# A change to a kernel

A Trainium2 kernel in Tile. Each change is traced through the code before it is run; then its result is given, and at the end why.

## The inputs

From the reference program:

~~~python
D_MODEL = 1024
BATCH = 1
SEQ = 512
DEPTH = 1
MIX_WIDTH = D_MODEL
S5_WIDTH = D_MODEL // 4
S5_GROUP_DIM = 16
S5_GROUPS = S5_WIDTH // S5_GROUP_DIM
S5_STATE = 64
SSD_INNER = MIX_WIDTH - S5_WIDTH
SSD_HEAD_DIM = 64
SSD_HEADS = SSD_INNER // SSD_HEAD_DIM
SSD_GROUPS = 4
SSD_HPG = SSD_HEADS // SSD_GROUPS
SSD_STATE = 128
SSD_CONV = 4
SSD_CHUNK = 128
SSD_CONV_DIM = SSD_INNER + 2 * SSD_GROUPS * SSD_STATE
IN_COLS = S5_WIDTH + SSD_INNER + SSD_CONV_DIM + SSD_HEADS
MEM_LEN = 256
XA_HEADS = 4
XA_HEAD_DIM = D_MODEL // XA_HEADS
D_FF = 256 * ((8 * D_MODEL // 3 + 255) // 256)
FFN_CONV = 3
NORM_EPS = 1e-6
CHUNK = 64
Q_BLOCK = 128
MIX_WIDTH_2 = D_MODEL
HG_WIDTH = MIX_WIDTH_2 // 2
HG_HEADS = 4
HG_DK = HG_WIDTH // HG_HEADS
FOX_WIDTH = MIX_WIDTH_2 - HG_WIDTH
FOX_HEADS = 8
FOX_DH = FOX_WIDTH // FOX_HEADS
IN_COLS_2 = 4 * HG_WIDTH + 3 * FOX_WIDTH + FOX_HEADS
N_EXPERT_GROUPS = 4
EXPERTS_PER_GROUP = 4
N_EXPERTS = N_EXPERT_GROUPS * EXPERTS_PER_GROUP
def setup_inputs(seed=0):
    out = dict(first_inputs(seed))
    for name, value in second_inputs(seed + 1).items():
        if name != "x":
            out[name + "_2"] = value
    return out
def setup_inputs(seed=0):
    import zlib
    import numpy as np
    out = dict(_drawn_inputs(seed))
    spreads = {}
    factors = {'s5_lambda_re': 8.0,
     's5_b_re': 3.371,
     's5_b_im': 2.96,
     's5_c_re': 4.027,
     's5_c_im': 2.936,
     'ssd_d': 3.092,
     'xa_norm_w': 6.327,
     'mem_norm_w': 5.215,
     'ffn_norm_w': 2.782,
     'ffn_conv_b': 4.276,
     'hg_norm_2': 4.115,
     'fox_norm_2': 3.467,
     'ffn_norm_2': 2.912,
     'b_group_2': 2.969,
     'b_expert_2': 6.669,
     'final_norm_2': 2.729}
    for name, (base, spread) in spreads.items():
        noise = np.random.default_rng([zlib.crc32(name.encode()), seed]).standard_normal(out[name].shape)
        drawn = base * np.exp(spread * noise) if base else spread * noise
        out[name] = __import__('jax').numpy.asarray(drawn.astype(out[name].dtype))
    for name, factor in factors.items():
        out[name] = (out[name] * factor).astype(out[name].dtype)
    return out
~~~

## The kernel

This version passes the check below. Parts that the changes do not touch are left out, as marked.

~~~python
import math
from contextlib import ExitStack
import concourse.bass as bass
import concourse.tile as tile
from concourse import mybir
F32 = mybir.dt.float32
F32R = mybir.dt.float32r
BF16 = mybir.dt.bfloat16
I32 = mybir.dt.int32
U32 = mybir.dt.uint32
AF = mybir.ActivationFunctionType
OP = mybir.AluOpType
# ... lines 13 to 15 left out
P = 128
T = 512
NT = 4
D = 1024
KD = 8
EPS = 1e-6
NEG = -1e30
def dap(t, off, dims):
    return bass.AP(tensor=t.tensor, offset=t.offset + off, ap=dims)
class Split:
    def __init__(s, hi, lo):
        s.hi, s.lo = hi, lo
class Back:
    def __init__(s):
        s.q = []
    def add(s, gen):
        s.q.append(gen)
    def adv(s, n):
        for _ in range(n):
            if not s.q:
                return
            try:
                next(s.q[0])
            except StopIteration:
                s.q.pop(0)
    def drain(s):
        while s.q:
            s.adv(1)
class Kern:
    def __init__(s, ctx, tc, A, out, dbg=None):
        s.ctx, s.tc, s.nc, s.A, s.out = ctx, tc, tc.nc, A, out
# ... lines 47 to 51 left out
    def pool(s, name, bufs=1, side=None, space=None, ctx=None):
        kw = {}
        if space is not None:
            kw["space"] = space
        if side is not None:
            kw["side"] = side
        return (ctx or s.ctx).enter_context(s.tc.tile_pool(name=name, bufs=bufs, **kw))
    def consts(s):
# ... lines 60 to 64 left out
        s.ident = c.tile([P, P], F32, name="ident")
        nc.vector.tensor_scalar(s.ident, jp, 0.0, None, op0=OP.is_equal)
# ... lines 67 to 77 left out
        nc.vector.tensor_scalar(s.neg_gt, jp, 0.0, NEG, op0=OP.is_gt, op1=OP.mult)
    def bcast(s, pool, src, off, n, name):
# ... lines 80 to 94 stand in the diff
        n = kk * cols
        hv = hi[:, :n].rearrange("p (k c) -> p k c", k=kk)
        lv = lo[:, :n].rearrange("p (k c) -> p k c", k=kk)
# ... lines 98 to 105 stand in the diff
        mm(ps, a.hi[asl], b.lo[bsl], start=False, stop=False)
        mm(ps, a.lo[asl], b.hi[bsl], start=False, stop=last)
    def rstd(s, ss, n, width, pool):
        nc = s.nc
        v = pool.tile([P, n], F32, name="rs_v")
        nc.vector.tensor_scalar(v, ss, 1.0 / width, EPS, op0=OP.mult, op1=OP.add)
# ... lines 112 to 125 left out
    def put_split(s, ps, hi, lo):
        s.nc.scalar.activation(hi, ps, AF.Copy)
        s.nc.vector.tensor_sub(lo, ps, hi.bitcast(F32))
    def transposes(s, src, k0, nk, dst, tt, dk=None):
        nc = s.nc
        dk = k0 if dk is None else dk
        ps = s.ptr.tile([P, 512], F32, name="tr")
# ... lines 133 to 135 left out
        sl = (slice(None), slice(dk, dk + nk), slice(tt * P, (tt + 1) * P))
        if isinstance(dst, Split):
            s.put_split(pv, dst.hi[sl], dst.lo[sl])
        else:
            nc.vector.tensor_copy(dst[sl], pv)
    def norm_T(s, x, gain, dst, tt):
# ... lines 142 to 144 left out
        for k0 in (0, 4):
            s.transposes(h, k0, 4, dst, tt)
    def new_hT(s, pool, name="hT", n=KD):
# ... lines 148 to 193 stand in the diff
            return pool.tile([P] + shape, F32, name=nm)
        y = t("sp_y")
        nc.scalar.activation(y, ax, AF.Exp, scale=-1.0)
# ... lines 197 to 211 left out
    def s5_params(s, pc, po):
        nc, A = s.nc, s.A
# ... lines 214 to 216 left out
        ld = pc.tile([8, 2], F32, name="s5_ld")
# ... lines 218 to 230 left out
        ps = s.ptr.tile([P, 512], F32, name="tr")
# ... lines 232 to 327 left out
        pg = pc.tile([P, 2, 8, 8], F32, name="s5_pg")
# ... lines 329 to 347 left out
        kk = pc.tile([P, 16, P], F32, name="s5_kk", tag="s5_B8")
# ... lines 349 to 375 left out
        xt = pc.tile([P, 8, 16, 8], F32, name="s5_xt")
# ... lines 377 to 392 left out
                ps = s.ptr.tile([P, 512], F32, name="tr")
# ... lines 394 to 417 left out
        nc, A = s.nc, s.A
        V = nc.vector
        ud = s.s5ud
        U = pu.tile([P, 16, 64], F32, name="s5_U")
# ... lines 422 to 437 left out
        t1 = pu.tile([P, 2, 8, 8], F32, name="s5_t1")
# ... lines 439 to 518 left out
        nc, A = s.nc, s.A
# ... lines 520 to 535 left out
        ps = s.psm.tile([P, 512], F32, name="sm")
# ... lines 537 to 540 left out
        cs = pd.tile([P, 2, 4, 12], F32, name="ssd_cs")
# ... lines 542 to 553 left out
        ps = s.psm.tile([P, 512], F32, name="sm")
        L = pl.tile([P, 3, P], F32, name="ssd_L", bufs=3)
        sl = slice(c * P, (c + 1) * P)
# ... lines 557 to 567 left out
    def ssd_main(s, pl, zs, mixT):
# ... lines 569 to 571 left out
        for c in range(4):
# ... lines 573 to 578 left out
                pt = s.ptr.tile([P, 512], F32, name="tr")
# ... lines 580 to 612 left out
            if c < 3:
                nx = pl.tile([P, 12, 64], F32, name="ssd_S", bufs=2)
                for half in range(2):
                    hs = slice(half * 6, half * 6 + 6)
# ... lines 617 to 638 left out
    def rows_T(s, pool, specs, name):
# ... lines 640 to 642 left out
        for src, off, k in specs:
            nc.gpsimd.dma_start(r[n:n + k, :], dap(src, off, [[P, k], [1, P]]))
            n += k
        ps = s.ptr.tile([P, 512], F32, name="tr")
        nc.tensor.transpose(ps[:, :n], r[:n, :], s.ident[:n, :n])
        cols = pool.tile([P, n], F32, name=name)
        nc.vector.tensor_copy(cols, ps[:, :n])
        return cols
    def mixer1(s):
        nc, A = s.nc, s.A
        V = nc.vector
        LD = 2828
# ... lines 655 to 657 left out
        hT = s.new_hT(s.hA)
        with ExitStack() as xc:
            xp = s.pool("x1", ctx=xc, side="right")
            x = xp.tile([P, NT, D], F32, name="x")
            for tt in range(NT):
                nc.sync.dma_start(x[:, tt], dap(A["x"], tt * P * D, [[D, P], [1, D]]))
            g = s.bcast(s.gain, A["mix_norm_w"], 0, D, "gain")
            s.cols1 = s.rows_T(s.cp, [(A["ssd_conv_w"], 0, 56), (A["ssd_conv_b"], 0, 14), (A["s5_d"], 0, 2),
# ... lines 666 to 672 stand in the diff
        pc = s.pool("s5c", ctx=pc_ctx, side="right")
        s.uT = po.tile([P, 2, 512], F32, name="uT")
        s.s5ud = s.dram.tile([256, 512], F32, name="s5_ud")
        def ev_u(m, ps):
            uP = s.tmp.tile([P, 512], F32, name="uP", tag="h")
            nc.scalar.activation(uP.rearrange("p (b a) -> p a b", b=8),
# ... lines 679 to 686 stand in the diff
                s.mm3(psd[:, tt * 12:tt * 12 + 12], hT, (slice(None), k, slice(tt * P, tt * P + P)),
                      wdt, (slice(None), k), k == 0, k == KD - 1)
        pd = s.pool("ssdd", ctx=ctx)
        for _ in s.ssd_dt(pd, psd[:, :48].rearrange("p (a b) -> p a b", a=4)):
            pass
        bg.add(s.s5_params(pc, po))
# ... lines 693 to 695 left out
        def conv(j, ps, dst):
            y = s.tmp.tile([P, 512], F32, name="cv", tag="h")
            nc.scalar.activation(y, ps, AF.Identity, scale=cw[:, 42 + j:43 + j], bias=cw[:, 56 + j:57 + j])
            for i in (1, 2, 3):
                V.scalar_tensor_tensor(y[:, i:], ps[:, :512 - i], cw[:, (3 - i) * 14 + j:(3 - i) * 14 + j + 1],
                                       y[:, i:], op0=OP.mult, op1=OP.add)
            nc.scalar.activation(dst, y, AF.Silu)
        def ev_bc(j0):
            def f(m, ps):
                j = j0 + m
                conv(j, ps, s.BT[:, j - 6] if j < 10 else s.CT[:, j - 10])
            return f
        def ev_x(j0):
# ... lines 709 to 714 stand in the diff
                nc.scalar.activation(s.xtok[:, :, (j0 + m) * P:(j0 + m + 1) * P],
                                     pt.rearrange("p (c t) -> p c t", c=4), AF.Copy)
            return f
        for j0 in (6, 8, 10, 12, 0, 2, 4):
            if j0 == 0:
                bg.drain()
                pc_ctx.close()
                pu_ctx = ExitStack()
                pu = s.pool("s5u", ctx=pu_ctx, side="right")
                xb2 = s.pool("xbc2", ctx=ctx)
# ... lines 725 to 746 stand in the diff
        po_ctx.close()
        s.kvp = s.pool("kv", ctx=s.kv_ctx, side="right")
        with ExitStack() as c2:
# ... lines 750 to 752 left out
            for _ in s.ssd_main(pl, s.zs, mixT):
# ... lines 754 to 756 left out
        return mixT
    def mem_kv(s, pm):
        nc, A = s.nc, s.A
        g = s.bcast(s.gain, A["mem_norm_w"], 0, D, "gain")
        memT = pm.tile([P, KD, 256], F32, name="memT")
        for tt in range(2):
            x = s.tmp.tile([P, D], F32, name="memx", tag="h")
            nc.sync.dma_start(x, dap(A["mem"], tt * P * D, [[D, P], [1, D]]))
            s.norm_T(x, g, memT, tt)
# ... lines 766 to 772 stand in the diff
                    nc.tensor.matmul(ps[:, :256], w[:, k, m * P:(m + 1) * P], memT[:, k], start=k == 0, stop=k == KD - 1)
                nc.scalar.activation(s.KT[:, 2 * u + m], ps[:, :256], AF.Copy)
# ... lines 775 to 781 stand in the diff
                        nc.tensor.matmul(pss[tt], memT[:, kg, tt * P:tt * P + P], w[:, k], start=kg == 0, stop=kg == 7)
            for tt in range(2):
                nc.scalar.activation(s.Vt[:, tt, half * 512:half * 512 + 512], pss[tt], AF.Copy)
    def xa_head(s, pool, h, q, oT):
        nc = s.nc
        V = nc.vector
        p = pool.tile([P, NT, 256], F32, name="xa_p", bufs=2)
        sm = s.stat.tile([P, NT], F32, name="xa_sum")
        nm = s.stat.tile([P, NT], F32, name="xa_nm")
        sc = 1.0 / 16.0
        for t2 in range(2):
            ps = s.psm.tile([P, 512], F32, name="sm")
            for i in range(2):
                tt = 2 * t2 + i
                for j in range(2):
                    nc.tensor.matmul(ps[:, i * 256:i * 256 + 256], q[:, j, tt * P:tt * P + P], s.KT[:, 2 * h + j],
                                     start=j == 0, stop=j == 1)
            n2 = nm[:, 2 * t2:2 * t2 + 2]
            V.tensor_reduce(n2, ps.rearrange("p (a b) -> p a b", a=2), AX.X, OP.max, negate=True)
            V.tensor_scalar_mul(n2, n2, sc)
            for i in range(2):
                tt = 2 * t2 + i
                nc.scalar.activation(p[:, tt], ps[:, i * 256:i * 256 + 256], AF.Exp, scale=sc, bias=nm[:, tt:tt + 1],
                                     accum_out=sm[:, tt:tt + 1])
            yield
        rs = s.stat.tile([P, NT], F32, name="xa_rs")
        V.reciprocal(rs, sm)
        pT = pool.tile([P, 2, T], F32, name="xa_pT", bufs=2)
        for tt in range(NT):
            V.tensor_scalar_mul(p[:, tt], p[:, tt], rs[:, tt:tt + 1])
        for j in range(2):
            ps = s.ptr.tile([P, 512], F32, name="tr")
            for tt in range(NT):
                nc.tensor.transpose(ps[:, tt * P:tt * P + P], p[:, tt, j * P:(j + 1) * P], s.ident)
            nc.scalar.activation(pT[:, j], ps, AF.Copy)
            yield
        for i in range(2):
            ps = s.psm.tile([P, 512], F32, name="sm")
            for j in range(2):
                nc.tensor.matmul(ps, s.Vt[:, j, h * 256 + i * P:h * 256 + i * P + P], pT[:, j], start=j == 0, stop=j == 1)
            s.put_split(ps, oT.hi[:, 2 * h + i], oT.lo[:, 2 * h + i])
            yield
    def normer(s, gain_src, dst):
        g = s.bcast(s.gain, gain_src, 0, D, "gain")
# ... lines 826 to 843 stand in the diff
        nc, A = s.nc, s.A
        V = nc.vector
        LD, F, NF = 5632, 2816, 22
        c = ExitStack()
        pa = s.pool("act", ctx=c)
        act = pa.tile([P, NF, T], F32, name="act")
        cw = s.cols2
        for j in range(11):
            def ev(i, ps):
                f = 2 * j + i % 2
                if i < 2:
                    y = s.tmp.tile([P, 512], F32, name="cv", tag="h")
                    nc.scalar.activation(y, ps, AF.Identity, scale=cw[:, 44 + f:45 + f], bias=cw[:, 66 + f:67 + f])
                    for d in (1, 2):
                        w = (2 - d) * NF + f
                        V.scalar_tensor_tensor(y[:, d:], ps[:, :512 - d], cw[:, w:w + 1], y[:, d:],
                                               op0=OP.mult, op1=OP.add)
# ... lines 861 to 867 stand in the diff
            g = k // KD
            if (half, g) not in cur:
                n = min(KD, NF - g * KD)
                a = s.new_hT(s.hA if (half + g) % 2 == 0 else s.hB)
                for i in range(n):
                    s.put_split(act[:, g * KD + i], a.hi[:, i], a.lo[:, i])
                cur[half, g] = a
            return cur[half, g]
        g1 = s.bcast(pa, A["final_norm_w"], 0, D, "gain1")
        g2 = s.bcast(s.gain, A["attn_norm_2"], 0, D, "gain")
        hT = []
        def after(tt):
            if not hT:
                hT.append(s.new_hT(s.hA))
            x = s.x[:, tt]
            r = s.row_rstd(x, D)
# ... lines 884 to 905 stand in the diff
        c2 = s.cols2
# ... lines 907 to 927 left out
            s.hg_mask[l] = m
# ... lines 929 to 937 stand in the diff
        k = pt.tile([P, T], F32, name="hg_k", bufs=2)
        nc.scalar.activation(k, f, AF.Copy, scale=-1.0, bias=1.0)
        b = pt.tile([P, T], F32, name="hg_b", bufs=2)
        V.tensor_tensor_scan(b, s.hg_rst, lf, 0.0, OP.mult, OP.add)
        yield
        ps = s.psm.tile([P, 512], F32, name="sm")
        for tt in range(NT):
            sl = slice(tt * P, tt * P + P)
            nc.tensor.matmul(ps[:, sl], k[:, sl], q[:, sl], start=True, stop=True)
        V.tensor_mul(PT[:, h], ps.rearrange("p (a b) -> p a b", a=NT), s.ident[:, None, :].to_broadcast([P, NT, P]))
        yield
        for l in range(6, -1, -1):
            m = 1 << l
            sh = [P, T // (2 * m), m]
            def halves(t):
# ... lines 953 to 965 left out
            for tt in range(NT):
                sl = slice(tt * P, tt * P + P)
# ... lines 968 to 981 left out
        ps = s.ptr.tile([P, 512], F32, name="tr")
        for tt in range(3):
# ... lines 984 to 986 left out
    def hgrn_out(s, pool, PT, kd, qx, el, v, gs, mixT):
# ... lines 988 to 990 left out
        for tt in range(NT):
            sl = slice(tt * P, tt * P + P)
            ps = s.psm.tile([P, 512], F32, name="sm")
            for h in range(4):
                hs = slice(h * P, h * P + P)
# ... lines 996 to 1025 left out
        nc, A = s.nc, s.A
# ... lines 1027 to 1035 left out
        ps = s.psm.tile([P, 512], F32, name="sm")
        for tt in range(NT):
# ... lines 1038 to 1045 left out
        pt = s.ptr.tile([P, 512], F32, name="tr")
# ... lines 1047 to 1052 left out
    def fox_main(s, pool, qa, ka, v, on):
        nc, A = s.nc, s.A
        V = nc.vector
        fn = s.bcast(pool, A["fox_norm_2"], 0, 64, "fox_fn")
        for tt in range(NT):
            n = (tt + 1) * P
            sl = slice(tt * P, tt * P + P)
            po = s.pmm.tile([P, 512], F32, name="mm")
            sm = s.stat.tile([P, 8], F32, name="fox_sm")
            nm = s.stat.tile([P, 8], F32, name="fox_nm")
            for h in range(8):
# ... lines 1064 to 1070 left out
                pt = s.ptr.tile([P, 512], F32, name="tr")
# ... lines 1072 to 1097 left out
    def mixer2(s, hT):
        nc, A = s.nc, s.A
        V = nc.vector
        LD = 3592
# ... lines 1102 to 1107 left out
        pt = s.pool("hgt", ctx=ct, side="right")
        PT = ph.tile([P, 4, NT, P], F32, name="hg_PT")
# ... lines 1110 to 1116 stand in the diff
                h = h0 + i % 2
                if i < 2:
                    t = pt.tile([P, T], F32, name="hg_f", bufs=2)
                    nc.scalar.activation(t, ps, AF.Sigmoid)
                    fq[h] = [t]
                else:
                    t = pt.tile([P, T], F32, name="hg_q", bufs=2)
# ... lines 1124 to 1148 stand in the diff
                    nc.scalar.activation(dst[0:64, 2 * (m0 + i) + j], ps[j * 64:j * 64 + 64], AF.Copy, scale=sc)
            return f
# ... lines 1151 to 1160 stand in the diff
        p2 = s.pool("m2b", ctx=c)
        on = p2.tile([P, NT, 512], F32, name="fox_on")
        vi = p2.tile([P, NT, 512], F32, name="hg_v")
# ... lines 1164 to 1175 stand in the diff
        bg.drain()
        s.dbg("fox_on", on)
        for tt in range(NT):
            s.transposes(on[:, tt], 0, 4, mixT, tt, dk=4)
        ct.close()
        c.close()
        return mixT
    def route_consts(s, pool):
        nc, A = s.nc, s.A
# ... lines 1185 to 1201 left out
    def route(s, pool, lg):
# ... lines 1203 to 1228 left out
        el = t([NT, 4], "el")
# ... lines 1230 to 1248 left out
        ps = s.psm.tile([P, 512], F32, name="sm")
        for tt in range(NT):
# ... lines 1251 to 1254 left out
        for tt in range(NT):
# ... lines 1256 to 1280 left out
    def slots(s, pool, rk, info):
        nc = s.nc
        V = nc.vector
        ps = s.psm.tile([P, 512], F32, name="sm")
        oh = pool.tile([P, NT, P], F32R, name="sl_oh", bufs=2)
        for tt in range(NT):
            V.tensor_scalar(oh[:, tt], s.slot, rk(tt), None, op0=OP.is_equal)
        for tt in range(NT):
# ... lines 1289 to 1293 left out
        ix = pool.tile([P, 1], I32, name="sl_i", bufs=3)
        V.tensor_scalar(ix, v[:, 1:2], big, None, op0=OP.add)
        return oh, v, ix
    def scatter(s, ys, ix):
        return s.nc.gpsimd.indirect_dma_start(out=s.yd[:, :],
                                              out_offset=bass.IndirectOffsetOnAxis(ap=ix[:, 0:1], axis=0),
                                              in_=ys, in_offset=None, bounds_check=2 * T - 1, oob_is_err=False)
    def pick(s, oh, put):
        for k0 in (0, 4):
            ps = s.ptr.tile([P, 512], F32, name="tr")
            for i in range(4):
                cs = slice((k0 + i) * P, (k0 + i + 1) * P)
                n = 0
                for tt in range(NT):
                    for part in (s.xn.hi, s.xn.lo):
                        s.nc.tensor.matmul(ps[:, i * P:(i + 1) * P], part[:, tt, cs], oh[:, tt],
# ... lines 1310 to 1346 stand in the diff
        rv = nc.values_load(s.cmax[0:1, 0:1], min_val=0, max_val=T)
        for b in range(1, 4):
            with tc_if(s.tc, rv > b * P):
                rb = pool.tile([P, NT, 16], F32, name="mo_rk")
                V.tensor_scalar_sub(rb, s.rk, float(b * P))
                with s.tc.For_i(0, 16, 1) as e:
# ... lines 1353 to 1356 left out
                    oh, v, ix = s.slots(pool, lambda tt: r1[:, tt:tt + 1], lambda tt: i1[:, tt])
                    xT = pool.tile([P, KD, P], F32, name="mo_x", tag="ex_xh", bufs=2)
                    s.pick(oh, lambda k0, ps: V.tensor_copy(xT[:, k0:k0 + 4], ps))
                    pss = []
                    for W in (A["w_gate_2"], A["w_up_2"]):
                        ps = s.pmm.tile([P, 512], F32, name="mm")
# ... lines 1363 to 1365 left out
                            w = s.rawp.tile([P, 4, 512], F32, name="raw")
# ... lines 1367 to 1372 left out
                    hT = pool.tile([P, 4, P], F32, name="mo_hT", tag="ex_hh", bufs=2)
                    ps = s.ptr.tile([P, 512], F32, name="tr")
# ... lines 1375 to 1377 left out
                    ys = pool.tile([P, D], F32, name="mo_y", tag="ex_y", bufs=3)
                    We = A["w_down_2"][0, bass.ds(e, 1)].rearrange("o (k p) c -> p (o k) c", p=P)
                    for half in range(2):
                        w = s.rawp.tile([P, 4, 512], F32, name="raw")
                        nc.sync.dma_start(w, We[:, :, half * 512:half * 512 + 512])
                        ps = s.pmm.tile([P, 512], F32, name="mm")
# ... lines 1384 to 1387 left out
    def moe(s, mixT):
        nc, A = s.nc, s.A
# ... lines 1390 to 1393 left out
        for tt in range(NT):
# ... lines 1395 to 1397 left out
        s.xn = Split(pr.tile([P, NT, D], F32R, name="xn_hi"), pr.tile([P, NT, D], F32R, name="xn_lo"))
# ... lines 1399 to 1405 left out
        def after(tt):
            x = s.x[:, tt]
            r = s.row_rstd(x, D)
            h = s.tmp.tile([P, D], F32, name="h", tag="h")
            V.scalar_tensor_tensor(h, x, r, g, op0=OP.mult, op1=OP.mult)
            hT = tp.tile([P, KD, P], F32, name="rt_h")
            for k0 in (0, 4):
                ps = s.ptr.tile([P, 512], F32, name="tr")
                for i in range(4):
                    nc.tensor.transpose(ps[:, i * P:(i + 1) * P], h[:, (k0 + i) * P:(k0 + i + 1) * P], s.ident)
                nc.scalar.activation(hT[:, k0:k0 + 4], ps.rearrange("p (k t) -> p k t", k=4), AF.Copy)
# ... lines 1417 to 1423 stand in the diff
        s.route(pr, lg)
        s.dbg("info", s.info)
        s.dbg("rk", s.rk)
        ct.close()
        s.hAc.close()
        pe = s.pool("ex", ctx=c)
# ... lines 1430 to 1449 stand in the diff
                y = pe.tile([P, D], F32, name="fin_y", tag="ex_y", bufs=3)
                (nc.sync if j else nc.scalar).dma_start(y, s.yd[j * T + tt * P:j * T + (tt + 1) * P, :])
# ... lines 1452 to 1457 left out
            nc.sync.dma_start(dap(s.out, tt * P * D, [[D, P], [1, D]]), o)
# ... lines 1459 to 1461 left out
def build(tc, A, out, dbg=None, upto=99):
    with ExitStack() as ctx:
        s = Kern(ctx, tc, A, out, dbg)
        s.consts()
# ... lines 1466 to 1472 stand in the diff
        s.gain = s.pool("gain", bufs=1)
        s.dram = s.pool("dram", space=DRAM)
        s.pmm = s.pool("pmm", bufs=4, space=PSUM)
# ... lines 1476 to 1480 left out
        mixT = s.mixer1()
        s.dbg("mixT", mixT.hi.bitcast(F32))
# ... lines 1483 to 1485 left out
        s.xd = s.dram.tile([T, D], F32, name="xd")
        s.x = xp.tile([P, NT, D], F32, name="x")
        for tt in range(NT):
# ... lines 1489 to 1495 stand in the diff
        hT = s.ffn(hT)
        s.dbg("x3", s.x)
        x1c.close()
        tmpc.close()
        mixT = s.mixer2(hT)
        s.dbg("mix2", mixT.hi.bitcast(F32))
        s.moe(mixT)
_INS = ["x", "mem", "mix_norm_w", "w_in", "s5_lambda_re", "s5_lambda_im", "s5_log_dt", "s5_b_re", "s5_b_im",
        "s5_c_re", "s5_c_im", "s5_d", "s5_w_glu", "ssd_conv_w", "ssd_conv_b", "ssd_dt_bias", "ssd_a_log", "ssd_d",
        "ssd_norm_w", "w_out", "xa_norm_w", "mem_norm_w", "xa_wq", "xa_wk", "xa_wv", "xa_wo", "ffn_norm_w",
# ... lines 1506 to 1513 left out
    arrays, A = {}, {}
# ... lines 1515 to 1517 left out
        A[name] = nc.dram_tensor(f"in_{name}", a.shape, mybir.dt.from_np(a.dtype), kind="ExternalInput").ap()
# ... lines 1519 to 1523 left out
~~~

## The check

Each version is built for the chip and then run in the instruction-level simulator with its race detector on. The run must end, and the outputs must be finite and agree with the reference within bounds. A version can fail by a data race, a semaphore race, a deadlock, NaN or inf, wrong values, a read of memory that it has not written, or a refusal by the build. The simulator fills memory that was never written with NaN and refuses most reads of bytes that still belong to an earlier tile. Tile gives a tile its slot at its first write; tiles of one tag take their slots in the order in which the code first writes them, while other ready work may be reordered; a deadlock over slots is found when the kernel is built.

## Change 1, to the kernel above

~~~diff
--- before.py
+++ after.py
@@ -80,15 +80,106 @@
         t = pool.tile([P, n], F32, name=name)
         s.nc.scalar.dma_start(t, dap(src, off, [[0, P], [1, n]]))
         return t
+    def plan_units(s):
+        U = []
+        def cols(n, c, ld, native=False):
+            U.append((n, c, ld, KD, 256, native))
+        def tok(n, c, ld, nk=KD, native=False):
+            for k in range(0, nk, 4):
+                U.append((n, k * P * ld + c, ld, min(4, nk - k), 512, native))
+        for c in [0] + [1024 + j * P for j in (6, 8, 10, 12, 0, 2, 4)]:
+            cols("w_in", c, 2828)
+        tok("w_in", 256, 2828)
+        cols("w_in", 768, 2828)
+        for u in range(4):
+            cols("xa_wk", u * 256, D, True)
+        for h in range(2):
+            tok("xa_wv", h * 512, D, native=True)
+        for h in range(2):
+            tok("w_out", h * 512, D)
+        for u in range(4):
+            cols("xa_wq", u * 256, D)
+        for h in range(2):
+            tok("xa_wo", h * 512, D)
+        for j in range(11):
+            cols("ffn_w_up", j * 256, 5632)
+            cols("ffn_w_up", 2816 + j * 256, 5632)
+        for h in range(2):
+            tok("ffn_w_down", h * 512, D, 22)
+        for h in (0, 2):
+            cols("w_in_2", 512 + h * P, 3592)
+            cols("w_in_2", h * P, 3592)
+        for c in (2048, 2304, 2560, 2816):
+            cols("w_in_2", c, 3592)
+        for c in (3072, 1024, 1536):
+            tok("w_in_2", c, 3592)
+        for h in range(2):
+            tok("w_out_2", h * 512, D)
+        for e in range(17):
+            if e < 16:
+                tok("w_gate_2", e * D * 512, 512)
+                tok("w_up_2", e * D * 512, 512)
+            if e:
+                for h in range(2):
+                    tok("w_down_2", (e - 1) * 512 * D + h * 512, D, 4)
+        s.units = U
+        s.u_take = s.u_load = s.u_split = 0
+        s.raw_live = s.hi_live = 0
+        s.held = []
+        s.got = {}
+        s.todo = []
+        s.bg = Back()
+        s.rate = 0
     def ring(s, kind):
         r = s.rings[kind]
         r.append(r.pop(0))
         return r[-1]
-    def load(s, src, off, ld, kk, cols, tag="raw", pool=None):
-        r = s.ring("raw").tile([P, 2048], F32, name=tag)
-        v = r[:, :kk * cols].rearrange("p (k c) -> p k c", k=kk)
-        s.nc.sync.dma_start(v, dap(src, off, [[ld, P], [P * ld, kk], [1, cols]]))
-        return v
+    def fill(s):
+        nr, nh = len(s.rings["raw"]), len(s.rings["hi"])
+        while True:
+            if s.u_load < len(s.units) and s.raw_live < nr:
+                n, off, ld, kk, cols, native = s.units[s.u_load]
+                r = s.ring("raw").tile([P, 2048], F32, name="raw")
+                v = r[:, :kk * cols].rearrange("p (k c) -> p k c", k=kk)
+                s.nc.sync.dma_start(v, dap(s.A[n], off, [[ld, P], [P * ld, kk], [1, cols]]))
+                s.got[s.u_load] = v
+                s.u_load += 1
+                s.raw_live += 1
+            elif s.u_split < s.u_load and s.units[s.u_split][5]:
+                s.u_split += 1
+            elif s.u_split < s.u_load and s.hi_live < nh:
+                n, off, ld, kk, cols, native = s.units[s.u_split]
+                s.got[s.u_split] = s.split(s.got[s.u_split], kk, cols)
+                s.u_split += 1
+                s.raw_live -= 1
+                s.hi_live += 1
+            else:
+                return
+    def wunit(s, n, off, ld, kk, cols, native=False, keep=0):
+        i = s.u_take
+        assert s.units[i] == (n, off, ld, kk, cols, native), (i, s.units[i], n, off)
+        while len(s.held) > keep:
+            if s.units[s.held.pop(0)][5]:
+                s.raw_live -= 1
+            else:
+                s.hi_live -= 1
+        s.held.append(i)
+        s.u_take += 1
+        s.fill()
+        assert s.u_split > i
+        todo, s.todo = s.todo, []
+        for k, f in todo:
+            if k:
+                s.todo.append((k - 1, f))
+            else:
+                f()
+        s.bg.adv(s.rate)
+        return s.got.pop(i)
+    def later(s, f, k=0):
+        s.todo.append((k, f))
+    def flush(s):
+        while s.todo:
+            s.todo.pop(0)[1]()
     def split(s, v, kk, cols):
         hi = s.ring("hi").tile([P, 2048], F32R, name="whi")
         lo = s.ring("lo").tile([P, 2048], F32R, name="wlo")
@@ -98,8 +189,13 @@
         s.nc.scalar.activation(hv, v, AF.Copy)
         s.nc.vector.tensor_sub(lv, v, hv.bitcast(F32))
         return Split(hv, lv)
-    def wunit(s, src, off, ld, kk, cols):
-        return s.split(s.load(src, off, ld, kk, cols), kk, cols)
+    def small(s, src, off, ld, cols):
+        r = s.wsm.tile([P, KD, 12], F32, name="ws_r")[:, :, :cols]
+        s.nc.gpsimd.dma_start(r, dap(src, off, [[ld, P], [P * ld, KD], [1, cols]]))
+        w = Split(s.wsm.tile([P, KD, 12], F32R, name="ws_h")[:, :, :cols],
+                  s.wsm.tile([P, KD, 12], F32R, name="ws_l")[:, :, :cols])
+        s.put_split(r, w.hi, w.lo)
+        return w
     def mm3(s, ps, a, asl, b, bsl, first, last):
         mm = s.nc.tensor.matmul
         mm(ps, a.hi[asl], b.hi[bsl], start=first, stop=False)
@@ -148,46 +244,53 @@
         hi = pool.tile([P, KD, T], F32R, name=name + "_hi", tag="hT_hi")
         lo = pool.tile([P, KD, T], F32R, name=name + "_lo", tag="hT_lo")
         return Split(hi, lo)
-    def projT(s, src, cols, ld, hT, evac, halves=False, ntok=T):
-        ws, pss = [], []
-        for c in cols:
-            ws.append(s.wunit(src, c, ld, KD, 256))
-            pss += [s.pmm.tile([P, 512], F32, name="mm") for _ in range(2)]
-        spans = ((0, 256), (256, 512)) if halves else ((0, ntok),)
-        for t0, t1 in spans:
-            for i, ps in enumerate(pss):
-                w, m = ws[i // 2], i % 2
+    def projT(s, src, cols, ld, hT, evac, halves=False):
+        def mms(w, pss, t0, t1):
+            for m, ps in enumerate(pss):
                 for k in range(KD):
                     s.mm3(ps[:, t0:t1], w, (slice(None), k, slice(m * P, (m + 1) * P)),
                           hT, (slice(None), k, slice(t0, t1)), k == 0, k == KD - 1)
-        for i, ps in enumerate(pss):
-            evac(i, ps)
+        def two():
+            return [s.pmm.tile([P, 512], F32, name="mm") for _ in range(2)]
+        def ev(u, pss):
+            for m, ps in enumerate(pss):
+                evac(2 * u + m, ps)
+        if halves:
+            ws, pss = [], []
+            for u, c in enumerate(cols):
+                ws.append(s.wunit(src, c, ld, KD, 256, keep=u))
+                pss.append(two())
+            for t0, t1 in ((0, 256), (256, 512)):
+                for w, p in zip(ws, pss):
+                    mms(w, p, t0, t1)
+            for u, p in enumerate(pss):
+                s.later(lambda u=u, p=p: ev(u, p))
+        else:
+            for u, c in enumerate(cols):
+                w = s.wunit(src, c, ld, KD, 256)
+                p = two()
+                mms(w, p, 0, T)
+                s.later(lambda u=u, p=p: ev(u, p))
     def projR(s, src, ld, nk, get, x, after, step=None):
         nc = s.nc
-        us = [(k, min(4, nk - k)) for k in range(0, nk, 4)]
         for half in range(2):
-            pss = [s.pmm.tile([P, 512], F32, name="mm") for _ in range(NT)]
             cs = slice(half * 512, half * 512 + 512)
-            def run(u, w, a, tt):
-                k0, n = u
-                for k in range(n):
-                    s.mm3(pss[tt], a, (slice(None), (k0 + k) % KD, slice(tt * P, tt * P + P)),
-                          w, (slice(None), k), k0 + k == 0, k0 + k == nk - 1)
-            tail = us[-2:] if half else []
-            for u in us[:len(us) - len(tail)]:
-                w = s.wunit(src, u[0] * P * ld + half * 512, ld, u[1], 512)
-                a = get(half, u[0])
+            pss = None
+            for k0 in range(0, nk, 4):
+                n = min(4, nk - k0)
+                w = s.wunit(src, k0 * P * ld + half * 512, ld, n, 512)
+                pss = pss or [s.pmm.tile([P, 512], F32, name="mm") for _ in range(NT)]
+                a = get(half, k0)
                 for tt in range(NT):
-                    run(u, w, a, tt)
+                    for k in range(n):
+                        s.mm3(pss[tt], a, (slice(None), (k0 + k) % KD, slice(tt * P, tt * P + P)),
+                              w, (slice(None), k), k0 + k == 0, k0 + k == nk - 1)
+                    if k0 + n == nk:
+                        nc.vector.tensor_add(x[:, tt, cs], x[:, tt, cs], pss[tt])
+                        if half:
+                            after(tt)
                 if step:
                     step()
-            ta = [(u, s.wunit(src, u[0] * P * ld + half * 512, ld, u[1], 512), get(half, u[0])) for u in tail]
-            for tt in range(NT):
-                for t in ta:
-                    run(*t, tt)
-                nc.vector.tensor_add(x[:, tt, cs], x[:, tt, cs], pss[tt])
-                if half:
-                    after(tt)
     def softplus_neg(s, pool, ax, shape):
         nc = s.nc
         def t(nm):
@@ -666,7 +769,8 @@
                                       (A["s5_lambda_re"], 0, 8), (A["s5_lambda_im"], 0, 8)], "cols1")
             for tt in range(NT):
                 s.norm_T(x[:, tt], g, hT, tt)
-        bg = Back()
+        bg = s.bg
+        s.rate = 8
         po_ctx = ExitStack()
         po = s.pool("s5o", ctx=po_ctx, side="right")
         pc_ctx = ExitStack()
@@ -679,8 +783,8 @@
                                  ps.rearrange("p (a b) -> p a b", b=8), AF.Copy)
             nc.scalar.dma_start(s.s5ud[m * P:(m + 1) * P, :], uP)
             V.tensor_copy(s.uT[:, m], ps)
-        s.projT(A["w_in"], [0], LD, hT, ev_u, halves=True)
-        wdt = s.split(s.load(A["w_in"], 2816, LD, KD, 12), KD, 12)
+        s.projT("w_in", [0], LD, hT, ev_u, halves=True)
+        wdt = s.small(A["w_in"], 2816, LD, 12)
         psd = s.psm.tile([P, 512], F32, name="sm")
         for tt in range(NT):
             for k in range(KD):
@@ -709,6 +813,8 @@
             def f(m, ps):
                 xt = s.tmp.tile([P, 512], F32, name="xt", tag="h")
                 conv(j0 + m, ps, xt)
+                s.later(lambda: tr(m, xt), 0)
+            def tr(m, xt):
                 pt = s.ptr.tile([P, 512], F32, name="tr")
                 for c in range(4):
                     nc.tensor.transpose(pt[:, c * P:(c + 1) * P], xt[:, c * P:(c + 1) * P], s.ident)
@@ -725,22 +831,23 @@
                 s.xtok = xb2.tile([P, 4, 768], F32, name="xtok")
                 s.zs = xb2.tile([P, 4, 768], F32, name="zs")
                 bg.add(s.s5_main(pu, s.dram, None))
-            s.projT(A["w_in"], [1024 + j0 * P], LD, hT, ev_x(j0) if j0 < 6 else ev_bc(j0))
-            bg.adv(8)
-        nxt = 0
+            s.projT("w_in", [1024 + j0 * P], LD, hT, ev_x(j0) if j0 < 6 else ev_bc(j0))
+        s.rate = 12
         for c0, cols, kk in ((0, 512, 4), (512, 256, 8)):
             pss = [s.pmm.tile([P, 512], F32, name="mm") for _ in range(NT)]
             for u in range(8 // kk):
-                w = s.wunit(A["w_in"], u * kk * P * LD + 256 + c0, LD, kk, cols)
+                w = s.wunit("w_in", u * kk * P * LD + 256 + c0, LD, kk, cols)
                 for tt in range(NT):
                     for k in range(kk):
                         kg = u * kk + k
                         s.mm3(pss[tt][:, :cols], hT, (slice(None), kg, slice(tt * P, tt * P + P)),
                               w, (slice(None), k), kg == 0, kg == 7)
-                    bg.adv(3)
-            for tt in range(NT):
-                nc.scalar.activation(s.zs[:, tt, c0:c0 + cols], pss[tt][:, :cols], AF.Silu)
+            def ev_z(c0=c0, cols=cols, pss=pss):
+                for tt in range(NT):
+                    nc.scalar.activation(s.zs[:, tt, c0:c0 + cols], pss[tt][:, :cols], AF.Silu)
+            s.later(ev_z)
         bg.drain()
+        s.flush()
         mixT = s.new_hT(s.hA)
         s.put_split(s.s5y, mixT.hi[:, 0:2], mixT.lo[:, 0:2])
         pu_ctx.close()
@@ -766,7 +873,7 @@
         s.KT = s.kvp.tile([P, KD, 256], F32, name="KT")
         s.Vt = s.kvp.tile([P, 2, D], F32, name="Vt")
         for u in range(4):
-            w = s.load(A["xa_wk"], u * 256, D, KD, 256)
+            w = s.wunit("xa_wk", u * 256, D, KD, 256, True)
             for m in range(2):
                 ps = s.pmm.tile([P, 512], F32, name="mm")
                 for k in range(KD):
@@ -775,7 +882,7 @@
         for half in range(2):
             pss = [s.pmm.tile([P, 512], F32, name="mm") for _ in range(2)]
             for u in range(2):
-                w = s.load(A["xa_wv"], u * 4 * P * D + half * 512, D, 4, 512)
+                w = s.wunit("xa_wv", u * 4 * P * D + half * 512, D, 4, 512, True)
                 for tt in range(2):
                     for k in range(4):
                         kg = u * 4 + k
@@ -826,18 +933,16 @@
         return lambda tt: s.norm_T(s.x[:, tt], g, dst, tt)
     def cross(s, hT):
         nc, A = s.nc, s.A
-        bg = Back()
         with ExitStack() as c:
             pool = s.pool("xa", ctx=c, side="right")
             oT = s.new_hT(s.hA)
             for h in range(4):
                 q = pool.tile([P, 2, T], F32, name="xa_q", bufs=2)
-                s.projT(A["xa_wq"], [h * 256], D, hT, lambda m, ps: nc.scalar.activation(q[:, m], ps, AF.Copy),
+                s.projT("xa_wq", [h * 256], D, hT, lambda m, ps, q=q: nc.scalar.activation(q[:, m], ps, AF.Copy),
                         halves=h == 0)
-                bg.add(s.xa_head(pool, h, q, oT))
-                bg.drain()
+                s.later(lambda h=h, q=q: [None for _ in s.xa_head(pool, h, q, oT)], 1 if h < 3 else 0)
             hF = s.new_hT(s.hB)
-            s.projR(A["xa_wo"], D, KD, lambda half, k: oT, s.x, s.normer(A["ffn_norm_w"], hF))
+            s.projR("xa_wo", D, KD, lambda half, k: oT, s.x, s.normer(A["ffn_norm_w"], hF))
         s.kv_ctx.close()
         return hF
     def ffn(s, hF):
@@ -861,7 +966,7 @@
                     nc.scalar.activation(act[:, f], y, AF.Silu)
                 else:
                     V.tensor_mul(act[:, f], act[:, f], ps)
-            s.projT(A["ffn_w_up"], [j * 256, F + j * 256], LD, hF, ev, halves=j == 0)
+            s.projT("ffn_w_up", [j * 256, F + j * 256], LD, hF, ev, halves=j == 0)
         s.dbg("act", act)
         cur = {}
         def get(half, k):
@@ -884,22 +989,23 @@
             V.scalar_tensor_tensor(x, x, r, g1, op0=OP.mult, op1=OP.mult)
             nc.sync.dma_start(s.xd[tt * P:(tt + 1) * P, :], x)
             s.norm_T(x, g2, hT[0], tt)
-        s.projR(A["ffn_w_down"], D, NF, get, s.x, after)
+        s.projR("ffn_w_down", D, NF, get, s.x, after)
         c.close()
         return hT[0]
     def projTok(s, src, col, ld, hT, evac, step=None):
-        pss = [s.pmm.tile([P, 512], F32, name="mm") for _ in range(NT)]
+        pss = None
         for u in range(2):
             w = s.wunit(src, u * 4 * P * ld + col, ld, 4, 512)
+            pss = pss or [s.pmm.tile([P, 512], F32, name="mm") for _ in range(NT)]
             for tt in range(NT):
                 for k in range(4):
                     kg = u * 4 + k
                     s.mm3(pss[tt], hT, (slice(None), kg, slice(tt * P, tt * P + P)), w, (slice(None), k),
                           kg == 0, kg == 7)
+                if u == 1:
+                    s.later(lambda tt=tt: evac(tt, pss[tt]))
                 if step:
                     step()
-        for tt in range(NT):
-            evac(tt, pss[tt])
     def hgrn_consts(s, pool):
         nc = s.nc
         V = nc.vector
@@ -929,9 +1035,10 @@
         s.hg_rst = pool.tile([P, T], F32, name="hg_rst")
         V.memset(s.hg_rst, 1.0)
         V.memset(s.hg_rst.rearrange("p (a b) -> p a b", b=P)[:, :, 0:1], 0.0)
-    def hgrn_head(s, pt, h, f, q, PT, kd, qx, el):
+    def hgrn_head(s, pt, h, fq, PT, kd, qx, el):
         nc = s.nc
         V = nc.vector
+        f, q = fq[h]
         lf = pt.tile([P, T], F32, name="hg_E", bufs=3)
         nc.scalar.activation(f, f, AF.Identity, scale=s.hg_lb[:, 1, h:h + 1], bias=s.hg_lb[:, 0, h:h + 1])
         nc.scalar.activation(lf, f, AF.Ln)
@@ -1110,7 +1217,7 @@
         kd = ph.tile([P, 4, 3, P], F32, name="hg_kd")
         qx = ph.tile([P, 4, T], F32, name="hg_qx")
         el = ph.tile([P, 4, NT], F32, name="hg_el")
-        bg = Back()
+        bg = s.bg
         fq = {}
         def ev_f(h0):
             def f(i, ps):
@@ -1124,25 +1231,23 @@
                     nc.scalar.activation(t, ps, AF.Silu)
                     fq[h].append(t)
             return f
-        W = A["w_in_2"]
+        W = "w_in_2"
         for h0 in (0, 2):
             s.projT(W, [512 + h0 * P, h0 * P], LD, hT, ev_f(h0), halves=h0 == 0)
             for h in (h0, h0 + 1):
-                bg.add(s.hgrn_head(pt, h, *fq[h], PT, kd, qx, el))
-            if h0 == 0:
-                bg.adv(10)
+                bg.add(s.hgrn_head(pt, h, fq, PT, kd, qx, el))
+            s.rate = 6
         qa = pf.tile([66, 8, T], F32, name="fox_q")
         ka = pf.tile([66, 8, T], F32, name="fox_k")
         nc.gpsimd.memset(qa[64:66], 1.0)
         nc.gpsimd.memset(ka[64:66], 1.0)
-        wf = s.split(s.load(W, 3584, LD, KD, 8), KD, 8)
+        wf = s.small(A[W], 3584, LD, 8)
         psf = s.psm.tile([P, 512], F32, name="sm")
         for tt in range(NT):
             for k in range(KD):
                 s.mm3(psf[:, tt * 8:tt * 8 + 8], hT, (slice(None), k, slice(tt * P, tt * P + P)),
                       wf, (slice(None), k), k == 0, k == KD - 1)
         s.fox_cum(pf, qa, ka, psf[:, :32].rearrange("p (a b) -> p a b", a=4))
-        bg.adv(3)
         def ev_qk(dst, sc, m0):
             def f(i, ps):
                 for j in range(2):
@@ -1151,10 +1256,10 @@
         for base, dst, sc in ((2048, qa, 0.125), (2560, ka, 1.0)):
             for u in range(2):
                 s.projT(W, [base + u * 256], LD, hT, ev_qk(dst, sc, 2 * u))
-                bg.adv(5)
         vf = pf.tile([P, NT, 512], F32, name="fox_v")
-        s.projTok(W, 3072, LD, hT, lambda tt, ps: nc.scalar.activation(vf[:, tt], ps, AF.Copy), lambda: bg.adv(2))
+        s.projTok(W, 3072, LD, hT, lambda tt, ps: nc.scalar.activation(vf[:, tt], ps, AF.Copy))
         bg.drain()
+        s.flush()
         ct.close()
         ct = ExitStack()
         pt = s.pool("foxt", ctx=ct, side="right")
@@ -1164,12 +1269,14 @@
         gs = p2.tile([P, NT, 512], F32, name="hg_g")
         hn = s.bcast(pt, A["hg_norm_2"], 0, P, "hg_n")
         bg.add(s.fox_main(pt, qa, ka, vf, on))
-        s.projTok(W, 1024, LD, hT, lambda tt, ps: nc.scalar.activation(vi[:, tt], ps, AF.Copy), lambda: bg.adv(4))
+        s.rate = 16
+        s.projTok(W, 1024, LD, hT, lambda tt, ps: nc.scalar.activation(vi[:, tt], ps, AF.Copy))
         def ev_g(tt, ps):
             nc.scalar.activation(gs[:, tt], ps, AF.Silu)
             g4 = gs[:, tt].rearrange("p (h d) -> p h d", h=4)
             V.tensor_mul(g4, g4, hn[:, None, :].to_broadcast([P, 4, P]))
-        s.projTok(W, 1536, LD, hT, ev_g, lambda: bg.adv(4))
+        s.projTok(W, 1536, LD, hT, ev_g)
+        s.flush()
         mixT = s.new_hT(s.hA)
         for _ in s.hgrn_out(pt, PT, kd, qx, el, vi, gs, mixT):
             bg.adv(2)
@@ -1310,37 +1417,42 @@
                                            start=n == 0, stop=n == 2 * NT - 1)
                         n += 1
             put(k0, ps.rearrange("p (k t) -> p k t", k=4))
-    def expert_up(s, pool, e, oh):
-        nc, A = s.nc, s.A
+    def expert_gate(s, pool, e, xT, which):
+        ps = s.pmm.tile([P, 512], F32, name="mm")
+        for u in range(2):
+            w = s.wunit(which, e * D * 512 + u * 4 * P * 512, 512, 4, 512)
+            for k in range(4):
+                s.mm3(ps, xT, (slice(None), u * 4 + k), w, (slice(None), k), u + k == 0, u * 4 + k == 7)
+        return ps
+    def expert_pick(s, pool, oh):
         xT = Split(pool.tile([P, KD, P], F32R, name="ex_xh", bufs=2), pool.tile([P, KD, P], F32R, name="ex_xl", bufs=2))
         s.pick(oh, lambda k0, ps: s.put_split(ps, xT.hi[:, k0:k0 + 4], xT.lo[:, k0:k0 + 4]))
-        pss = []
-        for W in (A["w_gate_2"], A["w_up_2"]):
-            ps = s.pmm.tile([P, 512], F32, name="mm")
-            pss.append(ps)
-            for u in range(2):
-                w = s.wunit(W, e * D * 512 + u * 4 * P * 512, 512, 4, 512)
-                for k in range(4):
-                    s.mm3(ps, xT, (slice(None), u * 4 + k), w, (slice(None), k), u + k == 0, u * 4 + k == 7)
+        return xT
+    def expert_h(s, pool, pg, pu):
         h = pool.tile([P, 512], F32, name="ex_h", bufs=2)
-        nc.scalar.activation(h, pss[0], AF.Silu)
-        nc.vector.tensor_mul(h, h, pss[1])
+        s.nc.scalar.activation(h, pg, AF.Silu)
+        s.nc.vector.tensor_mul(h, h, pu)
         return h
-    def expert_down(s, pool, e, h, v, ix):
-        nc, A = s.nc, s.A
+    def expert_hT(s, pool, h):
         hT = Split(pool.tile([P, 4, P], F32R, name="ex_hh", bufs=2), pool.tile([P, 4, P], F32R, name="ex_hl", bufs=2))
         ps = s.ptr.tile([P, 512], F32, name="tr")
         for i in range(4):
-            nc.tensor.transpose(ps[:, i * P:(i + 1) * P], h[:, i * P:(i + 1) * P], s.ident)
+            s.nc.tensor.transpose(ps[:, i * P:(i + 1) * P], h[:, i * P:(i + 1) * P], s.ident)
         s.put_split(ps.rearrange("p (k t) -> p k t", k=4), hT.hi, hT.lo)
+        return hT
+    def expert_down(s, pool, e, hT, v, ix):
+        nc = s.nc
         ys = pool.tile([P, D], F32, name="ex_y", bufs=3)
         for half in range(2):
-            w = s.wunit(A["w_down_2"], e * 512 * D + half * 512, D, 4, 512)
+            w = s.wunit("w_down_2", e * 512 * D + half * 512, D, 4, 512)
             ps = s.pmm.tile([P, 512], F32, name="mm")
             for k in range(4):
                 s.mm3(ps, hT, (slice(None), k), w, (slice(None), k), k == 0, k == 3)
-            nc.scalar.activation(ys[:, half * 512:half * 512 + 512], ps, AF.Copy, scale=v[:, 2:3])
-        return s.scatter(ys, ix)
+            def ev(half=half, ps=ps):
+                nc.scalar.activation(ys[:, half * 512:half * 512 + 512], ps, AF.Copy, scale=v[:, 2:3])
+                if half:
+                    s.scatter(ys, ix)
+            s.later(ev)
     def experts_more(s, pool):
         nc, A = s.nc, s.A
         V = nc.vector
@@ -1417,7 +1529,7 @@
             for k in range(KD):
                 nc.tensor.matmul(pl[:, tt * 20:tt * 20 + 20], hT[:, k], s.wr[:, k], start=k == 0, stop=k == KD - 1)
             s.put_split(h, s.xn.hi[:, tt], s.xn.lo[:, tt])
-        s.projR(A["w_out_2"], D, KD, lambda half, k: mixT, s.x, after)
+        s.projR("w_out_2", D, KD, lambda half, k: mixT, s.x, after)
         s.dbg("x4", s.x)
         lg = pr.tile([P, NT, 20], F32, name="rt_lg")
         V.tensor_add(lg, pl[:, :80].rearrange("p (t n) -> p t n", t=NT), s.rb[:, None, :].to_broadcast([P, NT, 20]))
@@ -1430,20 +1542,30 @@
         raw2 = s.pool("raw2", ctx=c, bufs=3)
         hi2 = s.pool("hi2", ctx=c)
         lo2 = s.pool("lo2", ctx=c)
-        s.rings["raw"] = [s.rawp, raw2, s.rawp, raw2, raw2]
-        s.rings["hi"] = [s.hip, hi2, s.hip]
-        s.rings["lo"] = [s.lop, lo2, s.lop]
+        s.rings["raw"] = [raw2, raw2, raw2, s.rawp, s.rawp]
+        s.rings["hi"] = [hi2, s.hip, s.hip]
+        s.rings["lo"] = [lo2, s.lop, s.lop]
         def prep(e):
             return s.slots(pe, lambda tt: s.rk[:, tt, e:e + 1], lambda tt: s.info[:, tt, e])
-        sl = [prep(0), prep(1)]
-        hs = []
+        sl = [prep(0)]
+        xT = s.expert_pick(pe, sl[0][0])
+        h = None
         for e in range(17):
             if e < 16:
-                hs.append(s.expert_up(pe, e, sl[e][0]))
+                pg = s.expert_gate(pe, e, xT, "w_gate_2")
             if e:
-                s.expert_down(pe, e - 1, hs[e - 1], *sl[e - 1][1:])
-            if e + 2 < 16:
-                sl.append(prep(e + 2))
+                hT = s.expert_hT(pe, h)
+            if e < 16:
+                if e + 1 < 16:
+                    sl.append(prep(e + 1))
+                    xn = s.expert_pick(pe, sl[e + 1][0])
+                pu = s.expert_gate(pe, e, xT, "w_up_2")
+                xT = xn
+            if e:
+                s.expert_down(pe, e - 1, hT, *sl[e - 1][1:])
+            if e < 16:
+                h = s.expert_h(pe, pg, pu)
+        s.flush()
         s.experts_more(pe)
         for tt in range(NT):
             for j in range(2):
@@ -1466,7 +1588,9 @@
         s.rawp = s.pool("raw", bufs=2)
         s.hip = s.pool("hi", bufs=2)
         s.lop = s.pool("lo", bufs=2)
-        s.rings = {"raw": [s.rawp], "hi": [s.hip], "lo": [s.lop]}
+        s.rings = {"raw": [s.rawp] * 2, "hi": [s.hip] * 2, "lo": [s.lop] * 2}
+        s.wsm = s.pool("wsm", bufs=1)
+        s.plan_units()
         s.stat = s.pool("stat", bufs=4)
         tmpc = ExitStack()
         s.tmp = s.pool("tmp", bufs=3, side="right", ctx=tmpc)
@@ -1489,7 +1613,7 @@
             s.nc.sync.dma_start(s.x[:, tt], dap(A["x"], tt * P * D, [[D, P], [1, D]]))
         s.cols2 = s.rows_T(s.cp, [(A["ffn_conv_w"], 0, 66), (A["ffn_conv_b"], 0, 22), (A["hg_lb_logits_2"], 0, 8)], "cols2")
         hT = s.new_hT(s.hB)
-        s.projR(A["w_out"], D, KD, lambda half, k: mixT, s.x, s.normer(A["xa_norm_w"], hT))
+        s.projR("w_out", D, KD, lambda half, k: mixT, s.x, s.normer(A["xa_norm_w"], hT))
         s.dbg("x1", s.x)
         hT = s.cross(hT)
         s.dbg("x2", s.x)
~~~

### Trace

1. Hunks in order.
- `plan_units`, `fill`, `wunit`, `later`, `flush`: a fixed list of weight units; raw loads and splits run ahead, counted by `raw_live` and `hi_live`; evacuations queue in `s.todo` and are called in a later `wunit`.
- `small`: new pool `wsm`, tags `ws_r`, `ws_h`, `ws_l`.
- `projT`, `projR`: evacuation of `pmm` banks in `projT` becomes `s.later(lambda u=u, p=p: ev(u, p))`; `projR` keeps immediate adds.
- `mixer1`: `tr` split from `ev_x`, `ev_z` deferred, `bg` shared with `s.rate`.
- `mem_kv`: native units.
- `cross`: `q=q` bound, heads deferred.
- `ffn`: only the call to `projT` changes, to a string source.
- `projTok`, `hgrn_head`, `mixer2`: deferred evacuation, `fq` passed as a dict.
- Experts: gate, pick, up and down reordered; rings of five raw and three hi/lo.
- `build`: rings `* 2`, `wsm`, `plan_units`.

2. Ring counts. With `raw` at 2, trip one of `fill` loads units 0 and 1, splits 0 (`raw_live` 1, `hi_live` 1), and loads and splits on until `hi_live` is 2 and `raw_live` is 2. Does a third hi tile get written while the first still has matmuls to come? `while len(s.held) > keep` runs at the next `wunit`, and the matmuls of the earlier unit are emitted before that in `projT`, `projR` and the z loop. In the halves case with two columns, `keep=u` is 1, so both stay counted. Every reuse of a slot follows all accessors of the old tile in the code. The native case keeps `raw_live` until the unit is popped from `held`, so its matmuls precede as well. No slot cycle comes from these rings.

3. Unit order. The plan has w_in columns 0, then 1024 + j·128 for 6, 8, 10, 12, 0, 2, 4; then `tok` at 256 (two units of 4 x 512) and 768 (8 x 256). `mixer1` asks `[0]`, the same j0 order, and `u * kk * P * LD + 256 + c0`, which gives 256, 256 + 512·2828, and 768. Down projection has 22 chunks: 4,4,4,4,4,2 in both places. The experts ask gate(e), up(e), down(e-1), matching the list. The assert holds.

4. `mixer1` evacuation. `ev_x(j0)` binds j0 as a parameter, and `lambda: tr(m, xt)` is a closure of one call of `f`, so each lambda sees its own `m` and `xt`. Tag `h` has 3 slots: cv0, xt0, cv1, then xt1 takes cv0's slot. At the next `wunit` the list is tr0, tr1, then the next ev, since the tr entries were appended during the previous `wunit`. Both xt are therefore read before four more tiles come. `ev_z` binds its names as defaults. `pmm`: each pair is evacuated inside the next `wunit`, before new matmuls are emitted, so 4 banks suffice. `s.flush()` precedes the use of `s.zs` by `ssd_main`.

5. `small`: `ws_r` is [128, 8, 12] fp32, 384 bytes, written by DMA before `put_split` reads it; the hi tile is written by ScalarE before VectorE reads it. Three such tags add about 1.2 KiB; the total cannot be formed from the printed lines.

6. `cross`. Heads carry delay 1 for h < 3. At the `wunit` for h=1 ev0 runs; at h=2 head0 then ev1; at h=3 head1 then ev2; at the first `xa_wo` unit head2, ev3, head3. Each q is written before its head, and with `bufs=2` q(h) follows head(h-2). `q=q` and `h=h` are bound, so the lambdas see their own values. `oT` is complete before the first matmul of `projR`.

7. `ffn`. The function is `def ev(i, ps):` inside `for j in range(11):`, and its first line is `f = 2 * j + i % 2`. It has no default for j. `projT` binds `u` and `p`, but `ev` reads j from the frame of `ffn` when it is called. When is it called? For j=0, `halves` is true, so both units are queued after all matmuls. `projT` returns, the loop sets j to 1, and the first `wunit` of the j=1 call pops the list. There `ev(0..3)` runs with j=1: i=0 writes `act[:, 2]`, i=1 writes `act[:, 3]`, and i=2,3 multiply those. `act[:, 0]` and `act[:, 1]` are not written.

8. Next trip, j=1, not halves. Unit 0 is queued, and the `wunit` of unit 1 runs it with j=1, rewriting `act[:, 2]` and `act[:, 3]`. Unit 1 (i=2,3) is queued and runs in the first `wunit` of j=2. Then f is 4 and 5, and `V.tensor_mul(act[:, f], act[:, f], ps)` reads `act[:, 4]`. Has anything written it? Its writer is the `i < 2` branch with f=4, which first runs in the second `wunit` of j=2, later in the code. So the multiply reads bytes of `act` that nothing has written.

9. Middle and last trips. At j=6 the pending pair from j=5 reads `act[:, 12]` and `act[:, 13]` before their Silu; then the Silu overwrites the product, so the up factor is lost. The pair from j=10 runs in the first `ffn_w_down` unit with j still 10, and is right. `act[:, 0]` and `act[:, 1]` remain unwritten and are read by `s.put_split(act[:, g * KD + i], ...)` at g=0, i=0,1 in both halves. Ordering by dependencies cannot mend this: the write of index 4 comes after the read in code, so it is kept behind it.

10. What do those bytes hold? `act` is 22·512·4 = 45056 bytes per partition in a fresh pool on the default side, where the `mixer1` pools opened with `ctx=ctx` stood earlier. The exact addresses depend on lines left out. Either earlier tiles' bytes lie there, and the read is refused, or they were never written and hold NaN.

11. Remaining places, briefly. `ev_f(h0)` takes h0 as a parameter; `fq[h]` is looked up in the generator body, after the deferred evacuation in the same `wunit`. `hg_f` with two slots is written for heads 2 and 3 before head 1 is emitted; head 1's work hangs on no tile behind that write in the printed lines, and other ready work may move ahead. `projTok` binds `tt`, and its `pss` belongs to one call. In the experts at e=15 `xT = xn` repeats an old name, but e=16 runs no gate.

12. Weighing. The late-bound j in `ffn` is certain on every schedule. Its first effect is a vector read of `act[:, 4]` before any write, with a later read of `act[:, 0]`. Wrong values or NaN would follow only if that read were let through. A build-time slot deadlock in `mixer2` is possible but not shown. The forecast is failure by a read of unwritten or stale bytes, with NaN the nearest alternative.

Verdict before the run: it reads memory that it has not written, or goes out of bounds (chance of passing: 3 in 100).

### Result

The version read memory that it had not written, or went out of bounds.

~~~text
RuntimeError: Attempt to read data for sbuf tensor act_3694 (id: 400) accessed memory that's potentially conflicting with
  - s5_oo_756 (line 429, 
~~~

## Trying a fix

Steps 7 to 10 found this: deferred calls of `ev` see the next trip's `j`. The message names `act_3694`, whose unwritten bytes still belong to `s5_oo_756` of line 429; it is cut there. A repair must bind `j` at the definition. No other printed deferred callback shares the slip.

~~~diff
--- before.py
+++ after.py
@@ -955,5 +955,5 @@
         cw = s.cols2
         for j in range(11):
-            def ev(i, ps):
+            def ev(i, ps, j=j):
                 f = 2 * j + i % 2
                 if i < 2:
~~~

Each deferred `ev` now keeps its own `j`, so the Silu into `act[:, f]` precedes its multiply and all 22 blocks are written before `get` reads them. The last pair runs in the first `ffn_w_down` unit, ahead of `get`. No tile or byte is added. The simulator was reached, so the build had found no slot deadlock; the risk left is a second fault in `mixer2` or the experts, which this read may have hidden. Chance of passing: 87 in 100.

The patched version passed the check.

The run confirms that binding `j` at the definition lets the whole kernel pass; the patched version was not run on a chip. The patch cures the fault, adds no order of its own and takes back no part of the change: the queued evacuations stay. Two sentences of the try are too broad. Not every deferred call saw the next trip's `j`: from j=1 on, the calls for unit 0, and those of the last pair, ran with their own `j`, as steps 8 and 9 have it. Binding at the definition is also not the only repair: by the code, an `s.flush()` at the end of each trip would call `ev` with its own `j` too; that was not run. The second fault that the forecast feared in `mixer2` or the experts did not show in this check.

## Why change 1 failed

The deciding rule is one of Python, not of the chip: a free loop variable is looked up when the closure is called. Before the change `projT` called `evac(i, ps)` before returning, so each call ran within its own trip. A chip would compute wrong FFN columns as well, since the instructions themselves carry the wrong indices; not run.

The trace in hindsight. Steps 7 and 8 decided it. The message settles step 10's doubt for the read it reports: the bytes counted as an earlier tile's, so the read was refused. It does not say which read of `act` that was: both the multiply on `act[:, 4]` and the split of `act[:, 0]` read unwritten bytes. Step 10 looked only to the default-side pools; the tile named has an `s5_` name, and the s5 pools printed in `mixer1` are opened with `side="right"`.

Step 1 is false: "only the call to `projT` changes, to a string source"; in `ffn` the `projR` call on `ffn_w_down` changes too.

Step 11 rested partly on left-out lines of `hgrn_head`. The slot deadlock that step 12 left possible in `mixer2` did not occur in the patched version, which differs only in `j=j`. Step 5's space total was left open; the build got through. Its three tags of 384 bytes are 1152 bytes, about 1.1 KiB rather than 1.2. Step 12's "first effect" is only the first bad read: the misplaced columns of step 7 come earlier.

To carry over. When a change turns an immediate callback into a queued one, check each closure for free variables that are rebound before the later call, loop variables among them, and work out the value each holds then.
